# A change to a kernel

A Trainium2 kernel in raw Bass. Each change is traced through the code before it is run; then its result is given, and at the end why.

## The inputs

From the reference program:

~~~python
D_MODEL = 2048
BATCH = 1
SEQ = 256
DEPTH = 1
N_MIXERS = 3
EPS = 1e-6
SB_HEADS = 16
SB_HEAD_DIM = D_MODEL // SB_HEADS
SB_WIDTH = SB_HEADS * SB_HEAD_DIM
Q_BLOCK = 128
GM_CHUNK = 128
GM_GROUPS = 16
GM_WIDTH = D_MODEL
GM_GROUP_DIM = GM_WIDTH // GM_GROUPS
SSD_INNER = 2 * D_MODEL
SSD_HEAD_DIM = 64
SSD_HEADS = SSD_INNER // SSD_HEAD_DIM
SSD_GROUPS = 8
SSD_HPG = SSD_HEADS // SSD_GROUPS
SSD_STATE = 128
SSD_CONV = 4
SSD_CHUNK = 128
SSD_CONV_DIM = SSD_INNER + 2 * SSD_GROUPS * SSD_STATE
SSD_PROJ = SSD_INNER + SSD_CONV_DIM + SSD_HEADS
MLP_HIDDEN = 4 * D_MODEL
N_A = len(range(0, DEPTH, N_MIXERS))
N_B = len(range(1, DEPTH, N_MIXERS))
N_C = len(range(2, DEPTH, N_MIXERS))
DEPTH_2 = 2
MIX = D_MODEL
D_MLA = MIX // 2
D_CONV = MIX - D_MLA
N_HEADS = 8
NOPE_DIM = 128
ROPE_DIM = 64
V_DIM = D_MLA // N_HEADS
QK_DIM = NOPE_DIM + ROPE_DIM
Q_LORA = 512
KV_LORA = 256
ROPE_THETA = 10000.0
CONV_K = 31
_drawn_inputs = setup_inputs
def setup_inputs(seed=0):
    out = dict(first_inputs(seed))
    for name, value in second_inputs(seed + 1).items():
        if name != "x":
            out[name + "_2"] = value
    return out
def setup_inputs(seed=0):
    import zlib
    import numpy as np
    out = dict(_drawn_inputs(seed))
    spreads = {}
    factors = {'norm_mix_g': 3.837,
     'norm_mlp_g': 3.291,
     'sb_q_norm_g': 8.0,
     'sb_k_norm_g': 8.0,
     'ada_b_2': 4.893,
     'norm_g_2': 3.779,
     'q_lat_g_2': 8.0,
     'kv_lat_g_2': 8.0,
     'q_norm_g_2': 8.0,
     'k_norm_g_2': 8.0,
     'glu_b_2': 8.0,
     'dw_b_2': 8.0,
     'conv_ln_g_2': 5.456,
     'conv_ln_b_2': 8.0,
     'b_pw_2': 8.0}
    for name, (base, spread) in spreads.items():
        noise = np.random.default_rng([zlib.crc32(name.encode()), seed]).standard_normal(out[name].shape)
        drawn = base * np.exp(spread * noise) if base else spread * noise
        out[name] = __import__('jax').numpy.asarray(drawn.astype(out[name].dtype))
    for name, factor in factors.items():
        out[name] = (out[name] * factor).astype(out[name].dtype)
    return out
~~~

## The kernel

This version passes the check below. Parts that the changes do not touch are left out, as marked.

~~~python
import numpy as np
import concourse.bass as bass
from concourse import mybir
from collections import defaultdict
from contextlib import ExitStack
F32 = mybir.dt.float32
F32R = mybir.dt.float32r
I32 = mybir.dt.int32
ALU = mybir.AluOpType
ACT = mybir.ActivationFunctionType
AXX = mybir.AxisListType.X
K = 1024
EPS = 1e-6
D = 2048
NR, NH, LA = 5, 4, 3
# ... lines 16 to 18 left out
    def up(self, *name):
        self.n += self.step
        self.value[name] = self.n
        return self.sem, self.step
    def at(self, *name):
        return self.sem, self.value.get(name, 1)
class Banks:
# ... lines 26 to 32 left out
    def ap(self, name):
        return self.P[:, self.first + self.use.get(name, 0) % 4, :]
    def filled(self, name):
        return self.sem_ready[self.use.get(name, 0) % 4], 1
    def ready(self, name):
        n = self.use.get(name, 0)
        return self.sem_ready[n % 4], n // 4 + 1
    def drained(self, name):
        return self.sem_emptied[self.use.get(name, 0) % 4], 1
    def emptied(self, name):
        n = self.use.get(name, 0)
        return self.sem_emptied[n % 4], n // 4 + 1
class Nothing:
    def wait_ge(self, *a, **k):
        return self
    then_inc = dma_start = matmul = transpose = activation = tensor_copy = tensor_tensor = wait_ge
    tensor_scalar = scalar_tensor_tensor = tensor_reduce = reciprocal = memset = preload_act_table_set = wait_ge
class Unit:
# ... lines 51 to 56 stand in the diff
        sem = lambda n: ctx.enter_context(nc.semaphore(n))
        at = [16512]
        def put(name, shape, dt=F32, off=None):
            size = int(np.prod(shape[1:])) * 4
            if off is None:
                off = at[0]
                at[0] += (size + 31) // 32 * 32
            return nc.alloc_sbuf_tensor_at(name, shape, dt, offset=off)
# ... lines 65 to 67 left out
        X = put("X", [128, 2, D])
        oA = at[0]
        AH = put("AH", [128, 16, 256], F32R)
        AL = put("AL", [128, 16, 256], F32R)
        oBH = at[0]
        BH = put("BH", [128, 16, 256], F32R)
        oBL = at[0]
# ... lines 75 to 81 stand in the diff
        MOD = put("MOD", [128, 2, 48])
        TRG = put("TRG", [128, 4, 64])
# ... lines 84 to 88 left out
        SCL = put("SCL", [128, 16])
        GQ = put("GQ", [128, 4])
        oS = at[0]
# ... lines 92 to 97 left out
        ONE = CST[:, 640:768]
# ... lines 99 to 110 left out
        RN = put("RN", [128, 2, 2, 512], off=oS + 16 * K)
        VR = put("VR", [128, 3, 128], off=oS + 24 * K)
        DR = put("DR", [31, 2, 1024], off=oS + 26 * K)
# ... lines 114 to 121 stand in the diff
        KLH = put("KLH", [128, 2, 256], F32R, off=o2 + 16 * K)
        KLL = put("KLL", [128, 2, 256], F32R, off=o2 + 18 * K)
        KV = put("KV", [128, 2, 512], off=o2 + 20 * K)
        QN = put("QN", [128, 2, 384], off=o2 + 24 * K)
        QR = put("QR", [128, 4, 64], off=o2 + 27 * K)
# ... lines 127 to 131 left out
        RK = put("RK", [128, 2, 64], off=o2 + 43 * K + 512)
        ULH = put("ULH", [128, 8, 256], F32R, off=oA)
        ULL = put("ULL", [128, 8, 256], F32R, off=oA + 8 * K)
# ... lines 135 to 142 stand in the diff
        QLH = put("QLH", [128, 4, 256], F32R, off=oBL + 8 * K)
        QLL = put("QLL", [128, 4, 256], F32R, off=oBL + 12 * K)
        UTk = put("UTk", [128, 128], off=oBL + 6 * K)
# ... lines 146 to 154 left out
        for g, names in enumerate(rows):
            for name, n in names:
                r = nrow[g]
                src = A[name][:, 0:128] if name in ("q_norm_g_2", "k_norm_g_2") else A[name].rearrange("a (r p) -> (a r) p", p=128)
# ... lines 159 to 166 left out
        of = lambda name, n, l: col[name][:, n * l:n * l + n]
        units, done, after, pairs_used, side = [], {}, defaultdict(list), [0, 0], [0]
        opened = {}
        def unit(g, c, src, r0, k0, nk, c0, w, first, last, pair=None):
            if first:
                p = side[0] if pair is None else pair
                side[0] = 1 - p
                opened[g, c] = (p, pairs_used[p])
                pairs_used[p] += 1
            done[g, c] = len(units)
            units.append(Unit(g, c, src, r0, k0, nk, c0, w, first, last, opened[g, c][0], opened[g, c][1]))
# ... lines 178 to 220 left out
            m1_units(e)
            m2_units(e - 1)
# ... lines 223 to 229 stand in the diff
            b = len(units)
            L0.append(b)
# ... lines 232 to 239 left out
            def z_units(c):
                c0, w = zc[c]
                for k in range(0, 16, 2):
# ... lines 243 to 251 stand in the diff
                    for i in range(n):
                        after[d + 4 + n + i].append(("lat_turn", l, c, i))
            def up_units(g):
                for k in (0, 2):
                    unit(("q", l), g, A["w_q_up_2"][l], k * 128, k, 2, 384 * g, 384, k == 0, k == 2)
                after[done[("q", l), g]].append(("q_evict", l, g))
                unit(("k", l), g, A["w_kv_up_2"][l], 0, 0, 2, 512 * g, 512, True, True)
                d = done[("k", l), g]
                after[d].append(("k_evict", l, g))
                after[d + 4] += [("att_turn", l, g, 0), ("att_turn", l, g, 1)]
                after[d + 5] += [("att_turn", l, g, 2), ("att_turn", l, g, 3)]
                after[d + 6] += [("att_scores", l, g, 0), ("att_scores", l, g, 1)]
                after[d + 7].append(("att_recip", l, g))
# ... lines 265 to 321 stand in the diff
        for u in range(NU):
            step = -1 if u < 2 else 0 if u < 4 else u - 4
            items.append(("w", u))
            split[step].append(len(items) - 1)
            while adas and u >= 16 and 192 - len(adas) < 192 * (u - 15) / (first_end - 48):
                nxt = u + 1
                items.append(("a", adas.pop(0)))
                split[nxt - 4].append(len(items) - 1)
# ... lines 330 to 335 stand in the diff
        for i in range(3, 8):
            after[i - 3].append(("x_turn", "qkv", i))
# ... lines 338 to 343 left out
        raw = [sem(f"raw{i}") for i in range(NR)]
        ada_used, w_high, w_low, unit_done = sem("ada_used"), sem("w_high"), sem("w_low"), sem("unit_done")
        pair_emptied = [sem("pair_emptied0"), sem("pair_emptied1")]
        T = Banks(P, 4, [sem(f"bank_ready{i}") for i in range(4)], [sem(f"bank_emptied{i}") for i in range(4)])
        s_cst, s_gain, s_vec, s_bias, s_out = sem("consts_in"), sem("gain_in"), sem("vectors_in"), sem("bias_in"), sem("stored")
        s_x = [sem(f"x_in{c}") for c in range(4)]
        tally = lambda n: Tally(sem(n))
        cols, c_act, angle_d, angle_a = tally("columns"), tally("c_act"), tally("angle_vec"), tally("angle_sin")
        sq_sum, ms, rstd = tally("square_sums"), tally("mean_square"), tally("rstd")
# ... lines 353 to 356 left out
        pads, tabs, sig = tally("pads"), tally("tables"), tally("sigmoid")
        lat_sq, lat_ms, lat_r, lat_n, lat_high = tally("lat_squares"), tally("lat_mean"), tally("lat_rstd"), tally("lat_normed"), tally("lat_high")
        kr_sq, kr_sum, kr_rot = tally("krope_squares"), tally("krope_sum"), tally("krope_rotated")
# ... lines 360 to 373 stand in the diff
        def psum(g, c, t, w=512):
            return P[:, 2 * opened[g, c][0] + t, 0:w]
        flat = lambda ap: ap.rearrange("p a b -> p (a b)")
        tiles = lambda ap: ap.rearrange("p (a b) -> p a b", b=128)
        low_of = {"qkv": (AH, AL), "wo": (BH, BL), "m1": (AH, AL)}
        for e in range(8):
# ... lines 380 to 386 stand in the diff
            x_ready["m1", c] = emptied("wo", c)
        def tensor_program(e):
# ... lines 389 to 393 left out
            def turn(pb, src, i, kt, last=None):
                for t in range(2):
                    m = e.transpose(pb[:, (2 * i + t) * 128:(2 * i + t + 1) * 128], src[:, t, kt * 128:(kt + 1) * 128], IDN)
                return m
# ... lines 398 to 402 left out
            def columns(part):
# ... lines 404 to 446 left out
            def sb_out(j, hp):
# ... lines 448 to 457 left out
                m.then_inc(*T.filled(("av", j, hp)))
            def hid_turn(c, i):
# ... lines 460 to 462 left out
                turn(pb, RN[:, c % 2, :, :], 1, 2 * i + 1).then_inc(*T.filled(("hid", c, i)))
            def h_turn(l, n):
                pb = bank(("h", l, n))
                e.wait_ge(*n_act.at(l, n // 2))
                e.wait_ge(*n_dve.at(l, n // 2))
                turn(pb, N, 0, 2 * n)
# ... lines 469 to 479 stand in the diff
                src = NQ if c == 4 else NK
                turn(pb, src, 0, 2 * i)
                turn(pb, src, 1, 2 * i + 1).then_inc(*T.filled(("lat", l, c, i)))
            def att_turn(l, g, which):
                pb = bank(("tt", l, g, which))
                e.wait_ge(*q_rot.at(l, g))
                e.wait_ge(*k_nrm.at(l, g))
                n = 128 if which < 2 else 64
                for h in range(2):
                    for t in range(2):
                        src = (QN[:, t, h * 192:h * 192 + 128], KV[:, t, h * 256:h * 256 + 128], QR[:, 2 * t + h, :], KR2[:, 2 * t + h, :])[which]
                        m = e.transpose(pb[0:n, (2 * h + t) * 128:(2 * h + t + 1) * 128], src, IDN)
                m.then_inc(*T.filled(("tt", l, g, which)))
            def att_scores(l, g, h):
# ... lines 494 to 507 left out
            def att_out(l, g):
# ... lines 509 to 516 left out
                m.then_inc(*T.filled(("ao", l, g)))
            def att_back(l, g):
                pb = bank(("ab", l, g))
                e.wait_ge(*T.emptied(("ao", l, g)))
                src = FB[:, g % 2, :].rearrange("p (t n) -> p t n", t=2)
                turn(pb, src, 0, 0)
# ... lines 523 to 542 stand in the diff
                e.wait_ge(*ln_p.at(l))
                for t in range(2):
                    m = e.matmul(pb[:, t * 128:(t + 1) * 128], ST[:, 78 + t:79 + t].to_broadcast([128, 128]), IDN, start=True, stop=True)
                m.then_inc(*T.filled(("lnr", l)))
            def gate_rows(l, j):
# ... lines 548 to 555 left out
            def p_turn(l, c, i):
# ... lines 557 to 560 left out
            tasks = dict(x_turn=x_turn, columns=columns, ada_sum=ada_sum, qk_turn=qk_turn, sb_scores=sb_scores, sb_sums=sb_sums, sb_out=sb_out,
                         hid_turn=hid_turn, h_turn=h_turn, glu=glu, lat_turn=lat_turn, att_turn=att_turn, att_scores=att_scores,
                         att_flip=att_flip, att_out=att_out, att_back=att_back, ln_mean=ln_mean, ln_var=ln_var, ln_scale=ln_scale,
                         gate_rows=gate_rows, p_turn=p_turn)
            def await_rows(g, k):
# ... lines 566 to 573 left out
                elif g[0] in ("q", "k"):
# ... lines 575 to 581 stand in the diff
            e.wait_ge(s_gain, 16)
            e.wait_ge(s_cst, 16)
            pb = bank(("mix", 0))
            e.transpose(pb[:, 0:16], VR[0:16, 0, :], CST[0:16, 0:16]).then_inc(*T.filled(("mix", 0)))
# ... lines 586 to 614 left out
        def scalar_program(e):
# ... lines 616 to 623 left out
            def x_turn(g, i):
                gain = VC[:, 0:16] if g == "qkv" else col["norm_mlp_g"]
                e.wait_ge(*(T.emptied(("mix", 0)) if g == "qkv" else cols.at("rest")))
                if g == "m1":
                    e.wait_ge(unit_done, done["qkv", 11] + 1)
# ... lines 629 to 633 left out
            def x_square(g, c):
# ... lines 635 to 641 stand in the diff
                    square_sum(JX[:, t, :], X[:, t, c * 512:(c + 1) * 512], ST[:, 64 + 4 * t + c:65 + 4 * t + c], sq_sum, g, c, t)
            def columns(part):
                e.wait_ge(*cols.at("rest"))
                e.activation(CC[:, :], col["c_2"], ACT.Silu).then_inc(*c_act.up(0))
            def angles(part):
                e.wait_ge(*angle_d.at("sin" if part == 0 else "cos"))
# ... lines 648 to 718 left out
            def h_turn(l, n):
                name = ("h", l, n)
                if n % 2:
# ... lines 722 to 725 left out
                    for i in range(2):
                        kt = 2 * n + i
                        m = e.activation(FB[:, n % 4, i * 256:(i + 1) * 256], T.ap(name)[:, i * 256:(i + 1) * 256], ACT.Identity,
                                         scale=SCL[:, kt:kt + 1], bias=MOD[:, l, kt:kt + 1])
                    m.then_inc(*T.drained(name))
                e.wait_ge(*T.emptied(name))
                e.activation(flat(AH[:, 2 * n:2 * n + 2, :]), FB[:, n % 4, :], ACT.Copy).then_inc(*h_high.up(l, n))
            def z_evict(l, c):
                g = ("z", l)
# ... lines 735 to 743 stand in the diff
                    e.activation(NQ[:, 0, :], psum(g, c, 0), ACT.Copy)
                    e.activation(NQ[:, 1, :], psum(g, c, 1), ACT.Copy).then_inc(*drained)
# ... lines 746 to 748 left out
                elif c == 5:
# ... lines 750 to 752 left out
                    m.then_inc(*drained)
# ... lines 754 to 756 left out
                else:
                    dst, f = (SMG, ACT.Silu) if c < 8 else (SCG, ACT.Copy)
# ... lines 759 to 803 left out
            def att_scores(l, g, h):
                isc, m = 192.0 ** -0.5, ST[:, 44 + 2 * h:46 + 2 * h]
                e.wait_ge(*mx.at(l, g, h))
                e.activation(SCO[:, h, 0:128], SCO[:, h, 0:128], ACT.Exp, scale=isc, bias=m[:, 0:1], accum_out=ST[:, 48 + 2 * h:49 + 2 * h])
                e.activation(SCO[:, h, 128:384], SCO[:, h, 128:384], ACT.Exp, scale=isc, bias=m[:, 1:2],
                             accum_out=ST[:, 49 + 2 * h:50 + 2 * h]).then_inc(*ex.up(l, g, h))
            def att_flip(l, g, h):
# ... lines 811 to 813 left out
                e.activation(PTB[:, h, :], T.ap(("pt", l, g, h))[:, 0:384], ACT.Copy).then_inc(*T.drained(("pt", l, g, h)))
# ... lines 815 to 858 stand in the diff
                e.activation(g, g, ACT.Silu).then_inc(*gact.up(l))
            def gate_rows(l, j):
                e.wait_ge(*T.ready(("gate", l, j)))
                e.activation(G[:, j * 512:(j + 1) * 512], T.ap(("gate", l, j)), ACT.Copy).then_inc(*T.drained(("gate", l, j)))
            def p_turn(l, c, i):
                kt = 8 + 4 * c + 2 * i
                e.wait_ge(*T.ready(("pt2", l, c, i)))
                e.activation(flat(BH[:, kt:kt + 2, :]), T.ap(("pt2", l, c, i)), ACT.Copy).then_inc(*p_high.up(l, c, i))
# ... lines 867 to 880 stand in the diff
            e.dma_start(VR[0:16, 0, :], A["norm_mix_g"].rearrange("a (r p) -> (a r) p", p=128)).then_inc(s_gain, 16)
            e.dma_start(CST[:, :], A["consts"]).then_inc(s_cst, 16)
# ... lines 883 to 888 left out
        def vector_program(e):
            def fma(o, x, s, y, op0, op1):
                return e.scalar_tensor_tensor(out=o, in0=x, scalar=s, in1=y, op0=op0, op1=op1)
            def low(o, x, h):
                return e.tensor_tensor(o, x, h.bitcast(F32), ALU.subtract)
# ... lines 894 to 911 left out
                e.tensor_reduce(ST[:, 72:74], ST[:, 64:72].rearrange("p (a b) -> p a b", b=4), AXX, ALU.add).then_inc(*ms.up(g, "sum"))
# ... lines 913 to 919 left out
                e.tensor_copy(VC[:, 178:274], pb[:, 256:352]).then_inc(*T.drained(("columns", 0)))
# ... lines 921 to 924 left out
                e.tensor_copy(DW[:, :, :, :].rearrange("p a b c -> p (a b c)"), T.ap(("columns", 1))[:, 0:496]).then_inc(*T.drained(("columns", 1)))
# ... lines 926 to 931 left out
                chain(e.tensor_scalar(kk, kk, 12582912.0, None, ALU.add), "up")
# ... lines 933 to 967 left out
                    e.tensor_tensor(TA[:, h, :], T.ap(("sum", j, h))[:, 0:384], TA[:, h, :], ALU.add).then_inc(*T.drained(("sum", j, h)))
# ... lines 969 to 1059 left out
            def att_recip(l, g):
# ... lines 1061 to 1063 left out
            def att_out(l, g):
                pb, f = T.ap(("ao", l, g)), FB[:, g % 2, :]
                e.wait_ge(*T.ready(("ao", l, g)))
                e.wait_ge(*rcp.at(l, g))
# ... lines 1068 to 1070 left out
                for t in range(2):
                    for h in range(2):
                        s = slice((2 * t + h) * 128, (2 * t + h + 1) * 128)
                        m = fma(f[:, s], pb[:, s], ST[:, 52 + 2 * h + t:53 + 2 * h + t], SMG[:, t, (2 * g + h) * 128:(2 * g + h + 1) * 128], ALU.mult, ALU.mult)
                m.then_inc(*T.drained(("ao", l, g)))
# ... lines 1076 to 1112 stand in the diff
                if c:
                    e.wait_ge(*T.ready(("pt2", l, 0, 1)))
                for t in range(2):
                    m = e.tensor_tensor(MP[:, t, :], psum(("p", l), c, t), SCG[:, t, c * 512:(c + 1) * 512], ALU.mult)
                m.then_inc(pair_emptied[opened[("p", l), c][0]], 1)
            def p_turn(l, c, i):
# ... lines 1119 to 1142 stand in the diff
                    r = RAW[:, i % NR, :]
                    if kind == "w":
                        size = units[n].nk * units[n].w
                        e.wait_ge(w_high, n + 1)
                        low(WL[:, n % NH, 0:size], r[:, 0:size], WH[:, n % NH, 0:size]).then_inc(w_low, 1)
# ... lines 1148 to 1154 stand in the diff
                            if q >= 0:
                                e.wait_ge(*T.ready(("ada", q // 6, q % 6)))
                            e.tensor_scalar(acc, r, CC[:, 0:1], None, ALU.mult).then_inc(ada_used, 1)
                        else:
                            e.wait_ge(ada_used, ada_of(l, pc, kt))
                            fma(acc, r, CC[:, kt:kt + 1], acc, ALU.mult, ALU.add).then_inc(ada_used, 1)
            e.wait_ge(*T.ready(("mix", 0)))
            e.tensor_copy(VC[:, 0:16], T.ap(("mix", 0))[:, 0:16]).then_inc(*T.drained(("mix", 0)))
# ... lines 1163 to 1167 left out
        def pool_program(e):
# ... lines 1169 to 1234 left out
                e.tensor_tensor(x, x, spread(ST[:, 28:32], 4, 192), ALU.mult).then_inc(*q_rot.up(l, g, "normed"))
# ... lines 1236 to 1239 left out
            def k_evict(l, g):
                kn = KV[:, :, :].rearrange("p t (h d) -> p (t h) d", h=2)[:, :, 0:128]
                e.wait_ge(*k_ms.at(l, g))
                power(ST[:, 40:44], ST[:, 36:40], 4).then_inc(*k_nrm.up(l, g, "rstd"))
                e.wait_ge(*k_nrm.at(l, g, "rstd"))
                e.tensor_tensor(kn, kn, spread(ST[:, 40:44], 4, 128), ALU.mult)
                e.wait_ge(*kr_rot.at(l))
                if g:
                    e.wait_ge(*T.ready(("tt", l, g - 1, 3)))
# ... lines 1249 to 1279 stand in the diff
                    if name in tasks:
                        tasks[name](*a)
        def sync_program(e):
            x_in = A["x"][0].rearrange("(t p) d -> p t d", p=128)
            def load(i):
# ... lines 1285 to 1290 left out
                        e.wait_ge(ada_used, ada_of(*m) + 1)
                if kind == "w":
# ... lines 1293 to 1298 stand in the diff
                e.dma_start(dst, src).then_inc(raw[i % NR], 16)
            for c in range(4):
                e.dma_start(X[:, :, c * 512:(c + 1) * 512], x_in[:, :, c * 512:(c + 1) * 512]).then_inc(s_x[c], 16)
                load(c)
            load(4)
            for dst, src, k in vload:
                e.dma_start(dst, src, **k).then_inc(s_vec, 16)
            for i in range(5, len(items)):
# ... lines 1307 to 1313 stand in the diff
            program(Nothing())
        for t in tallies:
            t.n = 0
        T.n = 0
# ... lines 1318 to 1364 left out
~~~

## The check

Each version is built for the chip and then run in the instruction-level simulator with its race detector on. The run must end, and the outputs must be finite and agree with the reference within bounds. A version can fail by a data race, a semaphore race, a deadlock, NaN or inf, wrong values, a read of memory that it has not written, or a refusal by the build. The simulator fills memory that was never written with NaN and refuses most reads of bytes that still belong to an earlier tile.

## Change 1, to the kernel above

~~~diff
--- before.py
+++ after.py
@@ -51,6 +51,7 @@
     def __init__(self, g, c, src, r0, k0, nk, c0, w, first, last, pair, n):
         self.g, self.c, self.src, self.r0, self.k0, self.nk, self.c0, self.w = g, c, src, r0, k0, nk, c0, w
         self.first, self.last, self.pair, self.n = first, last, pair, n
+        self.halves = g[0] == "z" and c < 4
 def build(nc, A, out):
     ctx = ExitStack()
     with ctx:
@@ -75,7 +76,7 @@
         BL = put("BL", [128, 16, 256], F32R)
         FB = put("FB", [128, 4, 512])
         oPB = at[0]
-        PB = put("PB", [128, 4, 256])
+        U0 = put("U0", [128, 2, 512])
         CST = put("CST", [128, 6 * 128 + 32 + 1])
         VC = put("VC", [128, 276])
         DW = put("DW", [128, 2, 8, 31])
@@ -114,8 +115,7 @@
         PI = put("PI", [128, 2], I32, off=oS + 34 * K)
         AG = put("AG", [128, 8, 64], off=oS + 35 * K)
         UT = put("UT", [128, 8, 286], off=oS)
-        LNS = put("LNS", [128, 4, 256], off=oS)
-        SQL = put("SQL", [128, 2, 512], off=oS + 4 * K)
+        SQL = put("SQL", [128, 4, 512], off=oS)
         o2 = oS + 9152
         SMG = put("SMG", [128, 2, 1024], off=o2)
         SCG = put("SCG", [128, 2, 1024], off=o2 + 8 * K)
@@ -135,8 +135,7 @@
         G = put("G", [128, D], off=oA + 16 * K)
         MP = put("MP", [128, 2, 512], off=oA + 24 * K)
         BR = put("BR", [1, 1024], off=oA + 28 * K)
-        UV = put("UV", [128, 2, 512], off=oBH)
-        UG = put("UG", [128, 2, 512], off=oBH + 4 * K)
+        U1 = put("U1", [128, 2, 512], off=oBH + 4 * K)
         CA = put("CA", [128, 8, 256], off=oBH + 8 * K)
         NQ = put("NQ", [128, 2, 512], off=oBL)
         NK = put("NK", [128, 2, 256], off=oBL + 4 * K)
@@ -223,7 +222,7 @@
         m2_units(7)
         first_end = len(units)
         after[first_end - 1].append(("rms", ("m2", 7)))
-        zc = [(1856, 512), (2880, 512), (2368, 512), (3392, 512), (0, 512), (512, 320), (832, 512), (1344, 512), (3904, 512), (4416, 512)]
+        zc = [(1856, 512), (2112, 512), (2368, 512), (2624, 512), (0, 512), (512, 320), (832, 512), (1344, 512), (3904, 512), (4416, 512)]
         L0, zend = [], []
         for l in range(2):
             w_in, w_o = A["w_in_2"][l], A["w_out_2"][l]
@@ -243,9 +242,8 @@
                     unit(("z", l), c, w_in, k * 128, k, 2, c0, w, k == 0, k == 14)
                 d = done[("z", l), c]
                 after[d].append(("z_evict", l, c))
-                if c in (1, 3):
-                    for i in range(4):
-                        after[d + 1 + i // 2].append(("glu", l, 2 * (c - 1) + i))
+                if c < 4:
+                    after[d + 1] += [("glu", l, 2 * c), ("glu", l, 2 * c + 1)]
                 if c in (4, 5):
                     n = 2 - (c - 4)
                     after[d + 2 + n].append(("lat_scale", l, c))
@@ -265,57 +263,57 @@
                 after[d + 8] += [("att_flip", l, g, 0), ("att_flip", l, g, 1)]
                 after[d + 9].append(("att_out", l, g))
                 after[d + 10].append(("att_back", l, g))
-            def p_units(c, pair):
+            def p_units(c):
                 for k in range(0, 8, 2):
-                    unit(("p", l), c, A["w_pw_2"][l], k * 128, k, 2, 512 * c, 512, k == 0, k == 6, pair)
+                    unit(("p", l), c, A["w_pw_2"][l], k * 128, k, 2, 512 * c, 512, k == 0, k == 6)
                 d = done[("p", l), c]
                 after[d].append(("p_evict", l, c))
                 after[d + 1].append(("p_turn", l, c, 0))
                 after[d + 2].append(("p_turn", l, c, 1))
-            def o_units(c, ks, pair):
-                for k in ks:
-                    unit(("o", l), c, w_o, k * 128, k, 2, 512 * c, 512, k == 0, k == 14, pair)
-            for c in range(7):
+            def o_units(part, c):
+                for k in range(8 * part, 8 * part + 8, 2):
+                    unit((("oa", "ob")[part], l), c, w_o, k * 128, k, 2, 512 * c, 512, k % 8 == 0, k % 8 == 6)
+                d = done[(("oa", "ob")[part], l), c]
+                after[d].append(("o_add", l, part, c))
+                if part and l == 0:
+                    after[d].append(("x_square", ("o", 0), c))
+            for c in (0, 1, 4, 5, 2):
                 z_units(c)
-            for g in range(3):
-                up_units(g)
-                z_units(7 + g)
+            up_units(0)
+            z_units(6)
+            z_units(3)
+            up_units(1)
+            z_units(7)
+            up_units(2)
+            z_units(8)
+            up_units(3)
+            z_units(9)
             zend.append(len(units))
-            up_units(3)
-            p0 = side[0]
-            p1 = 1 - p0
-            o_units(0, (0, 2), p0)
-            p_units(0, p1)
-            o_units(0, (4,), p0)
-            p_units(1, p1)
-            o_units(0, (6, 8, 10), p0)
-            o_units(1, (0, 2), p1)
-            o_units(0, (12, 14), p0)
-            o_units(1, range(4, 16, 2), p1)
-            o_units(2, range(0, 16, 2), p0)
-            o_units(3, range(0, 16, 2), p1)
             for c in range(4):
-                d = done[("o", l), c]
-                after[d].append(("o_add", l, c))
-                if l == 0:
-                    after[d].append(("x_square", ("o", 0), c))
+                o_units(0, c)
+            for c in range(2):
+                p_units(c)
+            for c in range(4):
+                o_units(1, c)
             if l == 0:
-                after[done[("o", 0), 3]].append(("rms", ("o", 0)))
-            for half in range(2):
-                s = b + 19 + 24 * half
-                for k in range(31):
-                    after[s + k - k // 4].append(("conv", l, half, k))
-            s = b + 67
-            after[s].append(("ln_mean", l))
+                after[done[("ob", 0), 3]].append(("rms", ("o", 0)))
+            for i in range(248):
+                after[b + 9 + i * 89 // 248].append(("conv", l, i))
+            after[b + 60].append(("ln_sum", l, 0))
+            s = b + 98
+            after[s].append(("ln_sum", l, 1))
+            after[s + 1].append(("ln_mean", l))
+            after[s + 2].append(("ln_centre", l))
             after[s + 4].append(("ln_var", l))
-            after[s + 5].append(("ln_scale", l))
+            after[s + 5].append(("ln_rstd", l))
+            after[s + 6].append(("ln_scale", l))
+            for cp in range(4):
+                after[s + 6 + cp].append(("ln_act", l, cp))
             s = zend[l] - 1
             after[s].append(("pw_bias", l))
-            for cp in range(4):
-                after[s + cp].append(("ln_act", l, cp))
-            after[s + 4].append(("gate_act", l))
             for j in range(4):
-                after[s + 4 + j].append(("gate_rows", l, j))
+                after[s + j].append(("gate_rows", l, j))
+            after[s + 9].append(("gate_act", l))
         NU = len(units)
         adas = [(l, pc, kt) for l in range(2) for pc in range(6) for kt in range(16)]
         items, step_of, split = [], {}, defaultdict(list)
@@ -330,6 +328,10 @@
                 if items[-1][1][2] == 15:
                     after[nxt - 1].append(("ada_sum", items[-1][1][0], items[-1][1][1]))
         assert not adas
+        landed, transfers = [], [0] * NR
+        for i, (kind, n) in enumerate(items):
+            transfers[i % NR] += 2 if kind == "w" and units[n].halves else 1
+            landed.append(16 * transfers[i % NR])
         ada_of = lambda l, pc, kt: 96 * l + 16 * pc + kt
         for i in range(3):
             after[-1].append(("x_turn", "qkv", i))
@@ -360,14 +362,13 @@
         q_sq, q_ms, q_rot, rot = tally("q_squares"), tally("q_mean"), tally("q_rotated"), tally("rotating")
         k_sq, k_ms, k_nrm = tally("k_squares"), tally("k_mean"), tally("k_normed")
         mx, ex, rcp, o_high = tally("score_max"), tally("score_exp"), tally("score_recip"), tally("o_high")
-        prod, conv_p, conv_d = tally("conv_product"), tally("conv_pool"), tally("conv_dve")
-        ln_d, ln_a, ln_p, ln_seen, ul_high, ul_low, gact = tally("ln_dve"), tally("ln_square"), tally("ln_rstd"), tally("ln_seen"), tally("ul_high"), tally("ul_low"), tally("gate_silu")
-        p_high, x_done_p, x_done_d = tally("p_high"), tally("x_added_pool"), tally("x_added_dve")
+        conv_d, x_mid = tally("conv"), tally("x_half_added")
+        ln_d, ln_a, ln_p, ul_high, ul_low, gact = tally("ln_dve"), tally("ln_square"), tally("ln_rstd"), tally("ul_high"), tally("ul_low"), tally("gate_silu")
+        p_high, x_done = tally("p_high"), tally("x_added")
         tallies = [cols, c_act, angle_d, angle_a, sq_sum, ms, rstd, x_high, h_high, h_low, n_act, n_dve, scl, qk_sq, qk_ms, qk_done, qk_red,
                    lnexp, tn_mask, a_exp, a_mask, bh_high, hid_sq, hid_high, hid_low, pads, tabs, sig, lat_sq, lat_ms, lat_r, lat_n, lat_high,
-                   kr_sq, kr_sum, kr_rot, q_sq, q_ms, q_rot, rot, k_sq, k_ms, k_nrm, mx, ex, rcp, o_high, prod, conv_p, conv_d,
-                   ln_d, ln_a, ln_p, ln_seen, ul_high, ul_low, gact, p_high, x_done_p, x_done_d]
-        POOL_CT = (3, 6, 7)
+                   kr_sq, kr_sum, kr_rot, q_sq, q_ms, q_rot, rot, k_sq, k_ms, k_nrm, mx, ex, rcp, o_high, conv_d, x_mid,
+                   ln_d, ln_a, ln_p, ul_high, ul_low, gact, p_high, x_done]
         def emptied(g, c):
             p, n = opened[g, c]
             return pair_emptied[p], n + 1
@@ -380,7 +381,7 @@
             low_of["m2", e] = (BH[:, 8 * (e % 2):8 * (e % 2) + 8, :], BL[:, 8 * (e % 2):8 * (e % 2) + 8, :])
         for l in range(2):
             low_of["z", l], low_of["q", l], low_of["k", l] = (AH, AL), (QLH, QLL), (KLH, KLL)
-            low_of["p", l], low_of["o", l] = (ULH, ULL), (BH, BL)
+            low_of["p", l], low_of["oa", l], low_of["ob", l] = (ULH, ULL), (BH, BL), (BH, BL)
         x_ready = {}
         for c in range(4):
             x_ready["qkv", c] = (s_x[c], 16)
@@ -469,11 +470,10 @@
                 turn(pb, N, 1, 2 * n + 1).then_inc(*T.filled(("h", l, n)))
             def glu(l, ct):
                 pb = bank(("glu", l, ct))
-                j, i = ct // 4, ct % 4
-                e.wait_ge(*emptied(("z", l), 2 * j))
-                e.wait_ge(*emptied(("z", l), 2 * j + 1))
-                turn(pb, UV, 0, i)
-                turn(pb, UG, 1, i).then_inc(*T.filled(("glu", l, ct)))
+                U = (U0, U1)[ct // 2 % 2]
+                e.wait_ge(*emptied(("z", l), ct // 2))
+                turn(pb, U, 0, ct % 2)
+                turn(pb, U, 1, 2 + ct % 2).then_inc(*T.filled(("glu", l, ct)))
             def lat_turn(l, c, i):
                 pb = bank(("lat", l, c, i))
                 e.wait_ge(*lat_n.at(l, c))
@@ -523,20 +523,17 @@
                 turn(pb, src, 1, 1).then_inc(*T.filled(("ab", l, g)))
             def ln_mean(l):
                 pb = bank(("lnm", l))
-                for ct in range(8):
-                    e.wait_ge(*(conv_p if ct in POOL_CT else conv_d).at(l, ct, 30))
-                    m = e.matmul(pb[:, 0:256], ONE, CA[:, ct, :], start=ct == 0, stop=ct == 7)
+                for part in range(2):
+                    e.wait_ge(*ln_d.at(l, "sum", part))
+                    m = e.matmul(pb[:, 0:256], ONE, FB[:, 2, part * 256:(part + 1) * 256], start=part == 0, stop=part == 1)
                 m.then_inc(*T.filled(("lnm", l)))
             def ln_var(l):
                 pb = bank(("lnv", l))
-                for cp in range(4):
-                    e.wait_ge(*ln_a.at(l, cp))
-                    for i in range(2):
-                        for t in range(2):
-                            m = e.matmul(pb[:, t:t + 1], SQL[:, cp % 2, i * 256 + t * 128:i * 256 + (t + 1) * 128], ONE[:, 0:1],
-                                         start=cp == 0 and i == 0 and t == 0, stop=cp == 3 and i == 1 and t == 1, skip_group_check=True)
-                    if cp < 3:
-                        m.then_inc(*ln_seen.up(l, cp))
+                for part in range(2):
+                    e.wait_ge(*ln_d.at(l, "squares", part))
+                    for t in range(2):
+                        m = e.matmul(pb[:, t:t + 1], FB[:, 3, part * 256 + t * 128:part * 256 + (t + 1) * 128], ONE[:, 0:1],
+                                     start=part == 0 and t == 0, stop=part == 1 and t == 1, skip_group_check=True)
                 m.then_inc(*T.filled(("lnv", l)))
             def ln_scale(l):
                 pb = bank(("lnr", l))
@@ -575,7 +572,7 @@
                     e.wait_ge(*T.emptied(("lat", g[1], 4 if g[0] == "q" else 5, k // 2)))
                 elif g[0] == "p":
                     e.wait_ge(*ul_low.at(g[1], k // 2))
-                elif k < 8:
+                elif g[0] == "oa":
                     e.wait_ge(*T.emptied(("ab", g[1], k // 2)))
                 else:
                     e.wait_ge(*T.emptied(("pt2", g[1], (k - 8) // 4, k // 2 % 2)))
@@ -635,7 +632,7 @@
                 if g == "in":
                     e.wait_ge(s_x[c], 16)
                 elif g[0] == "o":
-                    e.wait_ge(*(x_done_d if c == 3 else x_done_p).at(0, c, 1))
+                    e.wait_ge(*x_done.at(0, c, 1))
                 else:
                     e.wait_ge(*emptied(g, c))
                 for t in range(2):
@@ -735,9 +732,9 @@
                 wait_chunk(g, c)
                 drained = (pair_emptied[opened[g, c][0]], 1)
                 if c < 4:
-                    dst = UG if c % 2 else UV
+                    dst = (U0, U1)[c % 2]
                     if c > 1:
-                        e.wait_ge(*T.ready(("glu", l, 3)))
+                        e.wait_ge(*T.ready(("glu", l, 2 * c - 3)))
                     e.activation(dst[:, 0, :], psum(g, c, 0), ACT.Copy)
                     e.activation(dst[:, 1, :], psum(g, c, 1), ACT.Copy).then_inc(*drained)
                 elif c == 4:
@@ -815,44 +812,23 @@
             def att_back(l, g):
                 e.wait_ge(*T.ready(("ab", l, g)))
                 e.activation(flat(BH[:, 2 * g:2 * g + 2, :]), T.ap(("ab", l, g)), ACT.Copy).then_inc(*o_high.up(l, g))
-            def conv(l, half, k):
-                for ct in POOL_CT:
-                    if ct // 4 != half:
-                        continue
-                    x, w = UT[:, ct, k:k + 256], DW[:, l, ct, k:k + 1]
-                    if k == 0:
-                        e.wait_ge(*T.emptied(("glu", l, ct)))
-                        e.wait_ge(*T.emptied(("columns", 1)))
-                        e.activation(CA[:, ct, :], x, ACT.Identity, scale=w, bias=of("dw_b_2", 8, l)[:, ct:ct + 1]).then_inc(*prod.up(l, ct, k))
-                    else:
-                        if len(ring) > 3:
-                            e.wait_ge(*conv_p.at(*ring[-4]))
-                        e.activation(PB[:, len(ring) % 4, :], x, ACT.Copy, scale=w).then_inc(*prod.up(l, ct, k))
-                        ring.append((l, ct, k))
-            ring = []
-            def ln_var(l):
-                e.wait_ge(*ln_d.at(l, "centred"))
+            def ln_centre(l):
                 for cp in range(4):
-                    if cp > 1:
-                        e.wait_ge(*ln_seen.at(l, cp - 2))
-                    e.activation(SQL[:, cp % 2, :], flat(CA[:, 2 * cp:2 * cp + 2, :]), ACT.Square).then_inc(*ln_a.up(l, cp))
+                    e.wait_ge(*ln_d.at(l, "centred", cp // 2))
+                    e.activation(SQL[:, cp, :], flat(CA[:, 2 * cp:2 * cp + 2, :]), ACT.Square).then_inc(*ln_a.up(l, cp))
             def pw_bias(l):
                 e.wait_ge(unit_done, zend[l])
                 e.dma_start(BR[0:1, :], A["b_pw_2"][l:l + 1, :]).then_inc(s_bias, 16)
             def ln_act(l, cp):
                 lg, lb = of("conv_ln_g_2", 8, l), of("conv_ln_b_2", 8, l)
-                e.wait_ge(*ln_d.at(l, "normed"))
-                if cp > 1:
-                    e.wait_ge(*ul_low.at(l, cp - 2))
-                else:
-                    e.wait_ge(*T.ready(("lnv", l)))
+                e.wait_ge(*ln_d.at(l, "normed", cp // 2))
                 for i in range(2):
                     ct = 2 * cp + i
-                    m = e.activation(SQL[:, cp % 2, i * 256:(i + 1) * 256], CA[:, ct, :], ACT.Silu, scale=lg[:, ct:ct + 1], bias=lb[:, ct:ct + 1])
+                    m = e.activation(SQL[:, cp, i * 256:(i + 1) * 256], CA[:, ct, :], ACT.Silu, scale=lg[:, ct:ct + 1], bias=lb[:, ct:ct + 1])
                 m.then_inc(*ul_high.up(l, cp, "silu"))
                 e.wait_ge(unit_done, zend[l])
                 e.wait_ge(*ul_high.at(l, cp, "silu"))
-                e.activation(flat(ULH[:, 2 * cp:2 * cp + 2, :]), SQL[:, cp % 2, :], ACT.Copy).then_inc(*ul_high.up(l, cp))
+                e.activation(flat(ULH[:, 2 * cp:2 * cp + 2, :]), SQL[:, cp, :], ACT.Copy).then_inc(*ul_high.up(l, cp))
             def gate_act(l):
                 e.wait_ge(*emptied(("z", l), 9))
                 g = SCG[:, :, :].rearrange("p t n -> p (t n)")
@@ -867,14 +843,14 @@
             tasks = dict(x_turn=x_turn, x_square=x_square, columns=columns, angles=angles, qk_evict=qk_evict, v_evict=v_evict, qk_turn=qk_turn,
                          sb_scores=sb_scores, sb_sums=sb_sums, sb_out=sb_out, hid_evict=hid_evict, hid_turn=hid_turn, x_norm=x_norm, h_turn=h_turn,
                          z_evict=z_evict, glu=glu, lat_turn=lat_turn, q_evict=q_evict, k_evict=k_evict, att_turn=att_turn, att_scores=att_scores,
-                         att_flip=att_flip, att_back=att_back, conv=conv, ln_var=ln_var, pw_bias=pw_bias, ln_act=ln_act, gate_act=gate_act,
+                         att_flip=att_flip, att_back=att_back, ln_centre=ln_centre, pw_bias=pw_bias, ln_act=ln_act, gate_act=gate_act,
                          gate_rows=gate_rows, p_turn=p_turn)
             def highs(step):
                 for i in split[step]:
                     kind, n = items[i]
                     if kind == "w":
                         size = units[n].nk * units[n].w
-                        e.wait_ge(raw[i % NR], 16 * (i // NR + 1))
+                        e.wait_ge(raw[i % NR], landed[i])
                         if n >= NH:
                             e.wait_ge(unit_done, n - NH + 1)
                         e.activation(WH[:, n % NH, 0:size], RAW[:, i % NR, 0:size], ACT.Copy).then_inc(w_high, 1)
@@ -1076,37 +1052,44 @@
             def att_back(l, g):
                 e.wait_ge(*o_high.at(l, g))
                 low(flat(BL[:, 2 * g:2 * g + 2, :]), T.ap(("ab", l, g)), flat(BH[:, 2 * g:2 * g + 2, :])).then_inc(*T.drained(("ab", l, g)))
-            def conv(l, half, k):
-                for ct in range(4 * half, 4 * half + 4):
-                    if ct in POOL_CT:
-                        continue
-                    x, w = UT[:, ct, k:k + 256], DW[:, l, ct, k:k + 1]
-                    if k == 0:
-                        e.wait_ge(*T.emptied(("glu", l, ct)))
-                        e.wait_ge(*T.emptied(("columns", 1)))
-                        e.tensor_scalar(CA[:, ct, :], x, w, of("dw_b_2", 8, l)[:, ct:ct + 1], ALU.mult, ALU.add).then_inc(*conv_d.up(l, ct, 0))
-                    else:
-                        e.wait_ge(*conv_d.at(l, ct, k - 1))
-                        fma(CA[:, ct, :], x, w, CA[:, ct, :], ALU.mult, ALU.add).then_inc(*conv_d.up(l, ct, k))
-            def ln_mean(l):
+            def conv(l, i):
+                ct, k = 2 * (i // 62) + i % 2, i % 62 // 2
+                x, w = UT[:, ct, k:k + 256], DW[:, l, ct, k:k + 1]
+                if k == 0:
+                    e.wait_ge(*T.emptied(("glu", l, ct)))
+                    e.wait_ge(*T.emptied(("columns", 1)))
+                    e.tensor_scalar(CA[:, ct, :], x, w, of("dw_b_2", 8, l)[:, ct:ct + 1], ALU.mult, ALU.add).then_inc(*conv_d.up(l, ct, 0))
+                else:
+                    e.wait_ge(*conv_d.at(l, ct, k - 1))
+                    fma(CA[:, ct, :], x, w, CA[:, ct, :], ALU.mult, ALU.add).then_inc(*conv_d.up(l, ct, k))
+            def over_tiles(o, x):
+                return e.tensor_reduce(o, x.rearrange("p c n -> p n c"), AXX, ALU.add)
+            def ln_sum(l, part):
+                for ct in range(4 * part, 4 * part + 4):
+                    e.wait_ge(*conv_d.at(l, ct, 30))
+                over_tiles(FB[:, 2, part * 256:(part + 1) * 256], CA[:, 4 * part:4 * part + 4, :]).then_inc(*ln_d.up(l, "sum", part))
+            def ln_centre(l):
                 e.wait_ge(*T.ready(("lnm", l)))
-                e.tensor_scalar(LNS[:, 0, :], T.ap(("lnm", l))[:, 0:256], 1.0 / 1024, None, ALU.mult).then_inc(*T.drained(("lnm", l)))
-                e.wait_ge(*T.emptied(("lnm", l)))
+                mean = T.ap(("lnm", l))[:, 0:256].rearrange("p (a n) -> p a n", a=1).to_broadcast([128, 4, 256])
                 for i in range(2):
                     ca = CA[:, 4 * i:4 * i + 4, :]
-                    m = e.tensor_tensor(ca, ca, LNS[:, 0:1, :].to_broadcast([128, 4, 256]), ALU.subtract)
-                m.then_inc(*ln_d.up(l, "centred"))
-            def ln_var(l):
+                    m = fma(ca, mean, -1.0 / 1024, ca, ALU.mult, ALU.add).then_inc(*ln_d.up(l, "centred", i))
+                for i in range(2):
+                    e.wait_ge(*ln_a.at(l, 2 * i + 1))
+                    sq = SQL[:, 2 * i:2 * i + 2, :].rearrange("p a (c n) -> p (a c) n", c=2)
+                    over_tiles(FB[:, 3, i * 256:(i + 1) * 256], sq).then_inc(*ln_d.up(l, "squares", i))
+            def ln_rstd(l):
                 e.wait_ge(*T.ready(("lnv", l)))
                 e.tensor_scalar(ST[:, 76:78], T.ap(("lnv", l))[:, 0:2], 1.0 / 1024, EPS, ALU.mult, ALU.add).then_inc(*T.drained(("lnv", l)))
             def ln_scale(l):
                 e.wait_ge(*T.ready(("lnr", l)))
-                e.tensor_copy(LNS[:, 2, :], T.ap(("lnr", l))[:, 0:256]).then_inc(*T.drained(("lnr", l)))
-                e.wait_ge(*T.emptied(("lnr", l)))
-                e.tensor_tensor(CA[:, :, :], CA[:, :, :], LNS[:, 2:3, :].to_broadcast([128, 8, 256]), ALU.mult).then_inc(*ln_d.up(l, "normed"))
+                rstd = T.ap(("lnr", l))[:, 0:256].rearrange("p (a n) -> p a n", a=1).to_broadcast([128, 4, 256])
+                for i in range(2):
+                    ca = CA[:, 4 * i:4 * i + 4, :]
+                    e.tensor_tensor(ca, ca, rstd, ALU.mult).then_inc(*ln_d.up(l, "normed", i))
             def ln_act(l, cp):
                 e.wait_ge(*ul_high.at(l, cp))
-                low(flat(ULL[:, 2 * cp:2 * cp + 2, :]), SQL[:, cp % 2, :], flat(ULH[:, 2 * cp:2 * cp + 2, :])).then_inc(*ul_low.up(l, cp))
+                low(flat(ULL[:, 2 * cp:2 * cp + 2, :]), SQL[:, cp, :], flat(ULH[:, 2 * cp:2 * cp + 2, :])).then_inc(*ul_low.up(l, cp))
             def p_evict(l, c):
                 e.wait_ge(unit_done, done[("p", l), c] + 1)
                 e.wait_ge(*gact.at(l))
@@ -1119,24 +1102,26 @@
                 kt = 8 + 4 * c + 2 * i
                 e.wait_ge(*p_high.at(l, c, i))
                 low(flat(BL[:, kt:kt + 2, :]), T.ap(("pt2", l, c, i)), flat(BH[:, kt:kt + 2, :])).then_inc(*T.drained(("pt2", l, c, i)))
-            def o_add(l, c):
-                e.wait_ge(unit_done, done[("o", l), c] + 1)
+            def o_add(l, part, c):
+                g = (("oa", "ob")[part], l)
+                e.wait_ge(unit_done, done[g, c] + 1)
                 e.wait_ge(*T.emptied(("gate", l, c)))
+                if part:
+                    e.wait_ge(*(x_mid.at(l, 3, 1) if c == 0 else x_done.at(l, c - 1, 1)))
+                elif c:
+                    e.wait_ge(*x_mid.at(l, c - 1, 1))
                 for t in range(2):
-                    if c > 1:
-                        e.wait_ge(*x_done_p.at(l, c - 2, t))
-                    m = e.tensor_tensor(FB[:, (2 * c + t) % 4, :], psum(("o", l), c, t), G[:, c * 512:(c + 1) * 512], ALU.mult)
-                m.then_inc(pair_emptied[opened[("o", l), c][0]], 1)
-                if c == 3:
-                    e.wait_ge(*emptied(("o", l), 3))
-                    for t in range(2):
-                        o = X[:, t, c * 512:(c + 1) * 512]
-                        e.tensor_tensor(o, o, FB[:, (2 * c + t) % 4, :], ALU.add).then_inc(*x_done_d.up(l, c, t))
+                    m = e.tensor_tensor(FB[:, t, :], psum(g, c, t), G[:, c * 512:(c + 1) * 512], ALU.mult)
+                m.then_inc(pair_emptied[opened[g, c][0]], 1)
+                e.wait_ge(*emptied(g, c))
+                for t in range(2):
+                    o = X[:, t, c * 512:(c + 1) * 512]
+                    e.tensor_tensor(o, o, FB[:, t, :], ALU.add).then_inc(*(x_done if part else x_mid).up(l, c, t))
             tasks = dict(x_turn=x_turn, x_add=x_add, rms=rms, columns=columns, ada_sum=ada_sum, qk_norm=qk_norm, sb_scores=sb_scores, sb_sums=sb_sums,
                          sb_out=sb_out, hid_turn=hid_turn, mod_scale=mod_scale, x_norm=x_norm, h_turn=h_turn, h_low=h_low_, rope_tables=rope_tables,
                          glu=glu, z_evict=z_evict, lat_scale=lat_scale, lat_turn=lat_turn, q_evict=q_evict, k_evict=k_evict, att_turn=att_turn,
-                         att_scores=att_scores, att_recip=att_recip, att_out=att_out, att_back=att_back, conv=conv, ln_mean=ln_mean, ln_var=ln_var,
-                         ln_scale=ln_scale, ln_act=ln_act, p_evict=p_evict, p_turn=p_turn, o_add=o_add)
+                         att_scores=att_scores, att_recip=att_recip, att_out=att_out, att_back=att_back, conv=conv, ln_sum=ln_sum, ln_centre=ln_centre,
+                         ln_rstd=ln_rstd, ln_scale=ln_scale, ln_act=ln_act, p_evict=p_evict, p_turn=p_turn, o_add=o_add)
             def lows(step):
                 for i in split[step]:
                     kind, n = items[i]
@@ -1148,7 +1133,7 @@
                     else:
                         l, pc, kt = n
                         acc = ACC2[:, (6 * l + pc) % 2, :]
-                        e.wait_ge(raw[i % NR], 16 * (i // NR + 1))
+                        e.wait_ge(raw[i % NR], landed[i])
                         if kt == 0:
                             e.wait_ge(*c_act.at(0))
                             q = 6 * l + pc - 2
@@ -1249,31 +1234,11 @@
                 e.tensor_tensor(KR2[:, :, :].rearrange("p (t h) d -> p t h d", t=2),
                                 RK[:, :, :].rearrange("p t (h d) -> p t h d", h=1).to_broadcast([128, 2, 2, 64]),
                                 ST[:, 40:44].rearrange("p (t h d) -> p t h d", t=2, d=1).to_broadcast([128, 2, 2, 64]), ALU.mult).then_inc(*k_nrm.up(l, g))
-            def conv(l, half, k):
-                if k == 0:
-                    return
-                for ct in POOL_CT:
-                    if ct // 4 == half:
-                        if k == 1:
-                            e.wait_ge(*prod.at(l, ct, 0))
-                        else:
-                            e.wait_ge(*conv_p.at(l, ct, k - 1))
-                        e.wait_ge(*prod.at(l, ct, k))
-                        e.tensor_tensor(CA[:, ct, :], CA[:, ct, :], PB[:, ring[0] % 4, :], ALU.add).then_inc(*conv_p.up(l, ct, k))
-                        ring[0] += 1
-            ring = [0]
-            def ln_var(l):
+            def ln_rstd(l):
                 e.wait_ge(*T.emptied(("lnv", l)))
                 power(ST[:, 78:80], ST[:, 76:78], 2).then_inc(*ln_p.up(l))
-            def o_add(l, c):
-                if c == 3:
-                    return
-                e.wait_ge(*emptied(("o", l), c))
-                for t in range(2):
-                    o = X[:, t, c * 512:(c + 1) * 512]
-                    e.tensor_tensor(o, o, FB[:, (2 * c + t) % 4, :], ALU.add).then_inc(*x_done_p.up(l, c, t))
             tasks = dict(rms=rms, qk_evict=qk_evict, qk_norm=qk_norm, sb_scores=sb_scores, sb_sums=sb_sums, rope_tables=rope_tables, z_evict=z_evict,
-                         q_evict=q_evict, k_evict=k_evict, conv=conv, ln_var=ln_var, o_add=o_add)
+                         q_evict=q_evict, k_evict=k_evict, ln_rstd=ln_rstd)
             e.wait_ge(s_cst, 16)
             for step in range(-1, NU):
                 for name, *a in after[step]:
@@ -1293,6 +1258,13 @@
                     u = units[n]
                     dst = RAW[:, i % NR, 0:u.nk * u.w].rearrange("p (k n) -> p k n", k=u.nk)
                     src = u.src[u.r0:u.r0 + 128 * u.nk, u.c0:u.c0 + u.w].rearrange("(k p) n -> p k n", p=128)
+                    if u.halves:
+                        dst = dst.rearrange("p k (s n) -> p k s n", s=2)
+                        for k in range(2):
+                            r = u.r0 + 128 * k
+                            src = u.src[r:r + 128, u.c0:u.c0 + 1280].rearrange("p (s n) -> p s n", n=256)[:, 0:5:4, :]
+                            e.dma_start(dst[:, k, :, :], src).then_inc(raw[i % NR], 16)
+                        return
                 else:
                     l, pc, kt = n
                     dst, src = RAW[:, i % NR, :], A["ada_w_2"][l, kt * 128:(kt + 1) * 128, pc * 1024:(pc + 1) * 1024]
@@ -1307,7 +1279,7 @@
                 load(i)
             for c in range(4):
                 for t in range(2):
-                    e.wait_ge(*(x_done_d if c == 3 else x_done_p).at(1, c, t))
+                    e.wait_ge(*x_done.at(1, c, t))
                     e.dma_start(out[0, t * 128:(t + 1) * 128, c * 512:(c + 1) * 512], X[:, t, c * 512:(c + 1) * 512]).then_inc(s_out, 16)
             e.wait_ge(s_out, 128)
         for program in (tensor_program, scalar_program, vector_program, pool_program):
~~~

### Trace

1. The diff in its order.
- `Unit.halves` marks z units with c < 4.
- `PB` (4 KiB) becomes `U0` (4 KiB).
- `LNS` goes; `SQL` becomes [128,4,512] at oS.
- `UV`/`UG` go; `U1` sits at oBH+4K.
- `zc` takes new start columns.
- glu is scheduled after every c < 4.
- `p_units` loses its pair. `o_units` splits into "oa" and "ob" groups.
- Unit order, conv, ln_* and gate schedules change.
- `landed` replaces `16 * (i // NR + 1)`.
- Tallies `x_mid` and `x_done` come in, `conv_d` stays, and the product, pool and seen ones go.
- Tensor: glu, ln_mean, ln_var and await_rows change.
- Scalar: x_square, z_evict, ln_centre and ln_act change; its conv goes.
- Vector: conv, ln_sum, ln_centre, ln_rstd, ln_scale and o_add change.
- Pool: conv and o_add go.
- Sync: two DMAs per halves unit; the output waits are renamed.

2. Columns. `[c0:c0+1280]` in five blocks of 256, taken `0:5:4`, gives blocks 0 and 4. For c=0 these are 1856..2111 and 2880..3135. For c=3 they are 2624..2879 and 3648..3903, ending at 3904 where chunk 8 begins. Value and gate halves land side by side as 256+256, and glu transposes column blocks `ct % 2` and `2 + ct % 2`. The layout matches.

3. Raw semaphores. Could a partial count pass a wait? A halves item adds 32 to its slot, and `landed[i]` is 16 times all transfers up to and including it. The Trainium skill's DMA page warns that two DMAs in flight on one semaphore make intermediate counts meaningless. The wait here is for the full sum of both, so no intermediate value is used. The slot-release waits in `load` are partly left out. This holds on the printed lines.

4. Unit numbers from b: z0 0-7, z1 8-15, z4 16-23, z5 24-31, z2 32-39, up0 40-42, z6 43-50, z3 51-58, up1 59-61, z7 62-69, up2 70-72, z8 73-80, up3 81-83, z9 84-91. So zend = b+92. Then oa 92-107, p 108-115, ob 116-131. The total of 132 equals the old one (89+3+8+32).

5. Conv schedule. i=0 runs at b+9, with glu 0,1 at b+8. i=62 (ct 2) runs at b+31, glu at b+16. i=124 (ct 4) is at b+53, glu at b+40. i=186 (ct 6) is at b+75, glu at b+59. i=247 has 247*89//248 = 88, hence b+97, before ln_sum 1 at b+98. ln_sum 0 at b+60 needs i=123, at b+53. Each tap waits for `conv_d.at(l, ct, k - 1)`.

6. U0/U1 reuse. z_evict c=2 waits T.ready glu 1, and c=3 waits glu 3 (`2 * c - 3`), the last readers of U0 and U1. att_back g=2 writes BH tiles 4,5 over U1 at b+82, long after glu 7 at b+59. What else lies at oPB is left out.

7. SQL over UT. SQL takes 8192 bytes from oS, and UT takes 9152. Scalar squares wait on "centred", which follows lnm, which follows both sums, which wait for all of conv_d tap 30. No UT read remains. LNS plus the old SQL covered the same 8 KiB, so the pads question does not move; the pad writes are left out.

8. Operand legality. `fma(ca, mean, -1.0 / 1024, ca, ...)` has in0 in PSUM and in1 in SBUF. The PSUM page allows VectorE one PSUM tensor input. The ln_scale multiply also has one. The values are ca − mean/1024, as wanted.

9. o_add. It writes FB 0 and 1. The readers before it are att_back's transposes at b+93 (g=3) and b+82 (g=2), ahead of unit b+95 in the tensor queue; the tensor page states matmuls complete in program order, and `unit_done` of oa 0 is waited. Later calls wait `x_mid.at(l, c - 1, 1)`, `x_mid.at(l, 3, 1)` or `x_done.at(l, c - 1, 1)`, covering both the FB reads and X.

10. Scratch bank accounting. `emptied(name)` asks for `n // 4 + 1` on `sem_emptied[n % 4]`, so every use of a bank must give exactly one drained increment. Listing the removed blocks shows two that carried one:
- old vector ln_mean: `.then_inc(*T.drained(("lnm", l)))` on the scaled copy to LNS;
- old ln_scale: `.then_inc(*T.drained(("lnr", l)))` on the copy to LNS[:, 2].

Do the new readers give them? New ln_centre reads lnm in two fmas, and both carry `.then_inc(*ln_d.up(l, "centred", i))`. The squares reductions carry `ln_d.up(l, "squares", i)`. New ln_scale's two multiplies carry `ln_d.up(l, "normed", i)`. Scalar's ln_centre increments only `ln_a`, and pool has only ln_rstd. ln_rstd drains lnv alone. Nothing drains lnm or lnr.

11. Consequence. Let lnm be use n of T, its bank n % 4. After it `sem_emptied[n % 4]` stands at n//4 for good, one short. With no ada_sum between, lnv is n+1 (b+102), lnr n+2 (b+104), pt2(0,0) n+3 (b+112), and pt2(0,1) is n+4 at b+113. The body of `bank` is left out, but taking a bank again has to see the previous use emptied, that is n//4+1. That count cannot arrive, since the only later increment would come from the new use itself.

12. Does the verdict depend on that unseen wait? Suppose `bank` did not wait. The four pt2 turns (b+112, 113, 116, 117) are consecutive uses unless an ada_sum falls between, so they cover all four banks. ob's rows wait `T.emptied(("pt2", g[1], ...))` for all four. The one on lnm's bank needs its own n'//4+1 but can collect at most n'//4. The tensor queue is then stuck in an ob unit, so no later use can make up the difference. lnr's bank is short in the same way. An ada_sum between would only shift which name meets the shortfall.

13. After the stall tensor never finishes ob, `x_done` is never raised for layer 0, and sync's output waits never pass. This happens on every schedule.

14. Remaining places. gate_rows at b+91+j writes G over AL only after T.ready, whose matmul follows z9 in the tensor queue. gate_act at b+100 precedes p_evict at b+111. ul_low at b+104..107 precedes the p units at b+108. oa k=6 at b+95 waits ab 3, transposed at b+93. None of these blocks.

15. Weighing. The missing drained increments for lnm and lnr are certain and are met in layer 0 near b+113. An overlap at oPB is only possible and rests on unseen lines. The forecast is a hang: tensor waits on a bank-emptied semaphore that no instruction will raise.

Verdict before the run: it deadlocks (chance of passing: 4 in 100).

### Result

The version deadlocked.

~~~text
DeadlockException: Deadlock detected!
simulate(): machine quiescent with 10 timeline(s) still parked — deadlock:
  Core 0: PE waits for ACT, ACT waits for PE.
  Core 0: PE is stuck at I-17510 (EventSemaphore, just before kernel.py:397): bank_emptied2 (Sem117) is 45 and must be >= 46. ACT I-4496 (Activation, kernel.py:725) would add 1, but comes 60 instructions after I-4403, where ACT is stuck; 17 more instructions would add to it.
  Core 0: ACT is stuck at I-4403 (Activation, kernel.py:842): bank_ready2 (Sem113) is 46 and must be >= 47. PE I-17514 (Matmult, kernel.py:397) would add 1, but comes 4 instructions after I-17510, where PE is stuck; 18 more instructions would add to it.
  Core 0: DVE is stuck at I-8110 (TensorTensor, kernel.py:869): p_high (Sem183) is 1 and must be >= 2. ACT I-4403 (Activation, kernel.py:842) would add 1, but ACT is stuck at it; 6 more instructions would add to it.
  Core 0: SP is stuck at I-1565 (DMACopy, kernel.py:1271): w_low (Sem107) is 501 and must be >= 502. DVE I-8112 (TensorTensor, kernel.py:869) would add 1, but comes 1 instruction after I-8110, where DVE is stuck; 146 more instructions would add to it.
  Core 0: PL is stuck at I-9548 (Tens
~~~

## Trying a fix

Steps 10 and 11 found this. PE parks because bank_emptied2 is 45, not 46, short by lnm's increment. ACT awaits bank_ready2 47; DVE awaits p_high 2 in p_turn, so pt2(0,1) is stuck. lnr owes one as well. The last reader of each bank must drain it.

~~~diff
--- before.py
+++ after.py
@@ -815,5 +815,5 @@
             def ln_centre(l):
                 for cp in range(4):
-                    e.wait_ge(*ln_d.at(l, "centred", cp // 2))
+                    e.wait_ge(*(T.emptied(("lnm", l)) if cp > 1 else ln_d.at(l, "centred", 0)))
                     e.activation(SQL[:, cp, :], flat(CA[:, 2 * cp:2 * cp + 2, :]), ACT.Square).then_inc(*ln_a.up(l, cp))
             def pw_bias(l):
@@ -822,5 +822,5 @@
             def ln_act(l, cp):
                 lg, lb = of("conv_ln_g_2", 8, l), of("conv_ln_b_2", 8, l)
-                e.wait_ge(*ln_d.at(l, "normed", cp // 2))
+                e.wait_ge(*(T.emptied(("lnr", l)) if cp > 1 else ln_d.at(l, "normed", 0)))
                 for i in range(2):
                     ct = 2 * cp + i
@@ -1074,5 +1074,5 @@
                 for i in range(2):
                     ca = CA[:, 4 * i:4 * i + 4, :]
-                    m = fma(ca, mean, -1.0 / 1024, ca, ALU.mult, ALU.add).then_inc(*ln_d.up(l, "centred", i))
+                    m = fma(ca, mean, -1.0 / 1024, ca, ALU.mult, ALU.add).then_inc(*(T.drained(("lnm", l)) if i else ln_d.up(l, "centred", 0)))
                 for i in range(2):
                     e.wait_ge(*ln_a.at(l, 2 * i + 1))
@@ -1087,5 +1087,5 @@
                 for i in range(2):
                     ca = CA[:, 4 * i:4 * i + 4, :]
-                    e.tensor_tensor(ca, ca, rstd, ALU.mult).then_inc(*ln_d.up(l, "normed", i))
+                    e.tensor_tensor(ca, ca, rstd, ALU.mult).then_inc(*(T.drained(("lnr", l)) if i else ln_d.up(l, "normed", 0)))
             def ln_act(l, cp):
                 e.wait_ge(*ul_high.at(l, cp))
~~~

Each second half now drains its bank once, after both reads of it, and the scalar engine takes that increment as the sign that the second half of CA is ready. No instruction carries two increments, and the ln_d counts follow from the calls. The deadlock near the pt2 turns should go. What remains is a fault that it hid: the ob groups, layer 1 and the final values have not yet been run. Chance of passing: 80 in 100.

The patched version passed the check.

The run confirms that the four edits together let the program end with outputs within bounds; the patched version was not run on a chip. The patch cures the fault and gives up no overlap: the scalar engine still starts on each half of `CA` when that half is done. The increments for glu, lat and tt stand on left-out lines; the passing run met no other bank left short. No run tried the lnm and lnr edits apart. That bank 2 was lnm's rests on the left-out `bank`.

## Why change 1 failed

The rule comes from the code. `emptied` expects `n // 4 + 1` on `sem_emptied[n % 4]`, so each use of a scratch bank must raise that semaphore once. Before the change the two copies into `LNS` did so, one for lnm and one for lnr.

A chip would hang as well (not run). The wait cannot be met, and the Trainium skill's page on debugging hangs lists unsatisfiable semaphore waits as a cause.

The trace in hindsight. Step 10 decided the case by listing which increments left with the removed blocks, and step 11 placed the first shortfall; both hold.

Step 11 guessed at the left-out body of `bank` and assumed no ada_sum between. The tensor engine's wait in the message settles the first and agrees with the second. Step 12's fallback in the ob rows was not needed, as PE stopped earlier. The oPB overlap and the slot-release waits in `load` rested on left-out lines. The patch touches neither, and the patched version passed in the simulator, which does not settle them for a chip.

To carry over. When a copy out of a rotating PSUM bank is removed and later instructions read the bank directly, check that the bank's emptied semaphore is still raised exactly once per use, after the last of those reads, because one missing increment stops the next use of that bank.
